# A change to a kernel

A Trainium2 kernel in raw Bass. Each change is traced through the code before it is run; then its result is given, and at the end why.

## The inputs

From the reference program:

~~~python
D_MODEL = 1024
BATCH = 1
SEQ = 256
DEPTH = 1
DEC_BATCH = 1
DEC_SEQ = 512
PAST_LEN = 128
RET_HEADS = 8
RET_DK = 64
RET_DV = 64
RET_WIDTH = RET_HEADS * RET_DV
RET_CHUNK = 128
ROPE_BASE = 10000.0
HG_HEADS = 4
HG_DK = 128
HG_DV = 128
HG_KDIM = HG_HEADS * HG_DK
HG_WIDTH = HG_HEADS * HG_DV
HG_CHUNK = 64
HG_SUB = 8
D_FF = 2816
CONV_W = 3
EPS = 1e-6
IN_SPLITS = (RET_HEADS * RET_DK, RET_HEADS * RET_DK, RET_WIDTH, RET_WIDTH,
             HG_KDIM, HG_KDIM, HG_KDIM, HG_WIDTH, HG_WIDTH, D_MODEL, D_MODEL)
D_IN = 2 * RET_HEADS * RET_DK + 2 * RET_WIDTH + 3 * HG_KDIM + 2 * HG_WIDTH + 2 * D_MODEL
F32 = jnp.float32
kernel_name = "hybrid_retention_hgrn2_convffn_encoder"
_drawn_inputs = setup_inputs
def setup_inputs(seed: int = 0) -> dict:
    key = jax.random.key(seed)
    ks = jax.random.split(key, 16)
    def dense(k, shape, fan_in):
        return jax.random.normal(k, shape, F32) * fan_in ** -0.5
    def gain(k, shape):
        return 1.0 + 0.02 * jax.random.normal(k, shape, F32)
    return {
        "x_prompt": jax.random.normal(ks[0], (BATCH, SEQ, D_MODEL), F32),
        "x_sample": jax.random.normal(ks[1], (DEC_BATCH, DEC_SEQ, D_MODEL), F32),
        "w_in": dense(ks[2], (DEPTH, D_MODEL, D_IN), D_MODEL),
        "lower_bounds": 0.1 * jax.random.normal(ks[3], (DEPTH + 1, 2, HG_KDIM), F32),
        "w_ret_norm": gain(ks[4], (DEPTH, RET_WIDTH)),
        "w_hg_norm": gain(ks[5], (DEPTH, HG_WIDTH)),
        "w_ret_up": dense(ks[6], (DEPTH, RET_WIDTH, D_MODEL), RET_WIDTH),
        "w_hg_up": dense(ks[7], (DEPTH, HG_WIDTH, D_MODEL), HG_WIDTH),
        "w_out": dense(ks[8], (DEPTH, D_MODEL, D_MODEL), D_MODEL),
        "norm_mix": gain(ks[9], (DEPTH, D_MODEL)),
        "norm_ffn": gain(ks[10], (DEPTH, D_MODEL)),
        "w_ffn_in": dense(ks[11], (DEPTH, D_MODEL, 2 * D_FF), D_MODEL),
        "conv_w": dense(ks[12], (DEPTH, CONV_W, D_FF), CONV_W),
        "conv_b": 0.01 * jax.random.normal(ks[13], (DEPTH, D_FF), F32),
        "w_ffn_down": dense(ks[14], (DEPTH, D_FF, D_MODEL), D_FF),
        "norm_final": gain(ks[15], (D_MODEL,)),
    }
def setup_inputs(seed=0):
    import zlib
    import numpy as np
    out = dict(_drawn_inputs(seed))
    spreads = {}
    factors = {'lower_bounds': 8.0,
     'w_ret_norm': 28.754,
     'w_hg_norm': 27.09,
     'norm_mix': 3.305,
     'norm_ffn': 14.338,
     'conv_b': 39.736,
     'norm_final': 8.191}
    for name, (base, spread) in spreads.items():
        noise = np.random.default_rng([zlib.crc32(name.encode()), seed]).standard_normal(out[name].shape)
        drawn = base * np.exp(spread * noise) if base else spread * noise
        out[name] = jnp.asarray(drawn.astype(out[name].dtype))
    for name, factor in factors.items():
        out[name] = (out[name] * factor).astype(out[name].dtype)
    return out
~~~

## The kernel

This version passes the check below. Parts that the changes do not touch are left out, as marked.

~~~python
from contextlib import ExitStack
import numpy as np
import concourse.bass as bass
from concourse import mybir
ALU = mybir.AluOpType
ACT = mybir.ActivationFunctionType
F32 = mybir.dt.float32
F32R = mybir.dt.float32r
U32 = mybir.dt.uint32
P = 128
D = 1024
KD = D // P
NS, NP = 512, 256
T = NS + NP
NT = T // P
GROUPS = ((0, NS), (NS, NP))
HEADS_R, DK_R = 8, 64
PAIRS = HEADS_R // 2
HEADS_H = 4
FF = 2816
NF = FF // P
EPS = 1e-6
STRIP = NS + 3 * P
UNIT = 1024
HALF = T // 2
HK = KD // 2
PIECE = UNIT // 2
U_MIX = 8
U_HG = U_MIX * HEADS_H
U_UP = U_HG + HEADS_H
U_O0 = U_UP + 3 * KD
U_O1 = U_O0 + 4
U_D = U_O1 + 4
UNITS = U_D
NQ = NF // 2
STAGES = ((0, 5, (0, 1)), (5, 9, (2, 3)), (9, 13, (4, 5)), (13, 17, (6, 7)), (17, 22, (8, 9, 10)))
A11, A12, S2, S1, S3, A22, S4 = range(7)
def taken(lo, hi):
    out = []
    for i in range(lo, hi):
        behind = i > lo
        if i == 0:
            out += [(0, A11), (0, A12), (1, A11), (1, A12), (0, S1), (0, S2), (0, S3)]
            continue
        if i == 1:
            out += [(0, A22), (0, S4), (1, S2), (1, S1), (1, S3)]
            continue
        out += [(i, A11)] + [(i - 1, A22)] * behind + [(i, A12)] + [(i - 1, S4)] * behind + [(i, S2), (i, S1), (i, S3)]
    return out + [(hi - 1, A22), (hi - 1, S4)]
DOWN = [(A11, A12, S2, S1, S3, S4, A22)] * 4 + [(A11, A12, S2, S1, S4, S3, A22)]
DEST = {A11: (0, 0), A12: (0, 0), S2: (0, 1), S1: (1, 1), S3: (1, 1), S4: (0, 1), A22: (1, 0)}
# ... lines 52 to 58 stand in the diff
for _d, (_lo, _hi, _qs) in enumerate(STAGES):
    for _f in taken(_lo, _hi) + [(down_pair(_q), _x) for _x in DOWN[_d] for _q in _qs]:
        ORD[_f], PLACE[_f], PIECES[_p], FREED[_p] = len(ORD), _p, _f, (True, len(ORD) + 1)
        _p += 1
PLACES = _p
# ... lines 64 to 71 stand in the diff
def loads_of(j):
    return sum(raw_of(i) == raw_of(j) for i in SEQ[:SEQ.index(j) + 1])
def sums_of(j):
    return sum(i > 0 and raw_of(i) == raw_of(j) for i in SEQ[:SEQ.index(j) + 1])
def prior_of(j):
# ... lines 77 to 82 stand in the diff
REGION = 4 * (AF + 14 * HK * HALF)
TILES2 = (0, 3, 1, 2, 4, 5)
HY = {0: 0, 3: 1, 1: 2, 2: 3, 4: 0, 5: 4}
PLAIN = -1
FORMS = [(0, PLAIN), (1, A22), (1, S1), (1, S3), (1, S2), (1, S4), (2, PLAIN), (3, PLAIN),
         (4, S1), (5, S1), (4, S2), (5, S2), (4, S3), (5, S3), (4, A22), (5, A22), (4, S4), (5, S4)]
FORMS_AT = {1: FORMS[0:1], 2: FORMS[1:4], 3: FORMS[4:7], 4: FORMS[7:8]}
SUMS = (S1, S3, S2, S4)
GATE_SUMS = (S3, S1, S2, S4)
FIRST_SUMS = (S1, S2, S3, A22)
V_MIX, V_FFN, V_GATE, V_CONV, V_LB = 0, 8, 16, 24, 24 + 4 * NF
V_N = V_LB + 16
LEVELS = [1 << i for i in range(9)]
JOBS = ["hoT", "roT", "diag", 1, 2, 4, "hgT", 8, 16, 32, 64, 128, 256, "hgPV", "rvT"]
MERGED = ["roT", "diag", 1, 2, 4, 8, 16, 32, 64]
MOVED = ["hoT", "hgT", 128, 256, "hgPV", "rvT"]
GATED = [0, 1, 2, 4, 5, 6, 3, 7]
def strided(ap, offset, dims):
    return bass.AP(tensor=ap.tensor, offset=ap.offset + offset, ap=[list(ap.ap[0])] + dims)
def facing(ap, s, t0, n):
    return strided(ap, t0, [[2 * s, n // (2 * s)], [T + s, 2], [1, s]])
def jobs_done(hd, job):
    return len(JOBS) * hd + JOBS.index(job) - 1
def merged_to(hd, job):
    return len(MERGED) * hd + MERGED.index(job)
def moved_to(hd, job):
    return len(MOVED) * hd + MOVED.index(job)
def after(eng, sem, value):
    if not isinstance(value, int) or value > 0:
        eng.wait_ge(sem, value)
def at(i):
    return bass.ds(i, 1)
def build(nc, x_s, x_p, units, pairs, vec, w_final, ident_d, masks_d, rot_d, strips_d, y_s, y_p):
    with ExitStack() as ctx:
        def sem(name):
            return ctx.enter_context(nc.semaphore(name))
        def persistent(name, shape, dtype=F32):
            return ctx.enter_context(nc.sbuf_tensor(name, shape, dtype))
        def region(*tensors):
            with ExitStack() as phase:
                return [phase.enter_context(nc.sbuf_tensor(n, s, d)) for n, s, d in tensors]
        raw = persistent("raw", [P, 2, UNIT])
        ring = persistent("ring", [P, 8, 2, PIECE], F32R)
        ident = persistent("ident", [P, P])
        vecs = persistent("vecs", [P, V_N])
        hn, x_in, xn, y32, junk = region(
            ("hn", [P, 2, KD, T], F32R),
            ("x_in", [P, NT, D], F32), ("xn0", [P, 2, D], F32), ("y32_0", [P, 2, D], F32), ("junk0", [P, D], F32))
        (_, oT, kdup, _, rot, masks, rgate, qsplit, otok, tree_t, tree_q, tree_k, qh, yc, pt, vT, hv, swp,
         sig, qT, klow, rv, strips, lb, lbt, hstat) = region(
            ("n0", [P, 2 * KD * T], F32),
            ("oT", [P, KD, T], F32), ("kdup", [P, 2, T], F32R), ("gap0", [P, 2048 - 2 * T], F32), ("rot", [P, 2, T], F32),
            ("masks", [P, 7, P], F32), ("rgate", [P, T], F32), ("qsplit", [P, 2, T], F32R), ("otok", [P, 2, T], F32),
            ("tree_t", [P, 4 * T], F32), ("tree_q", [P, 2, T], F32), ("tree_k", [P, 2, T], F32),
            ("qh", [P, T], F32), ("yc", [P, T], F32), ("pt", [P, 4 * NS + 2 * NP], F32),
            ("vT", [P, T], F32), ("hv", [P, T], F32), ("swp", [P, T], F32),
            ("sig", [P, 2, T], F32), ("qT", [P, T], F32), ("klow", [P, 2, T], F32R), ("rv", [P, T], F32),
            ("strips", [P, 2, STRIP], F32),
            ("lb", [P, 2, 8], F32), ("lbt", [P, 3, 8], F32), ("hstat", [P, 3, NT + 2 * NT], F32))
        _, osq, _, kT = region(
            ("d0", [P, 2 * KD * T + KD * T + 2048 + 2 * T + 7 * P + T], F32), ("osq", [P, 2, T], F32),
            ("d1", [P, 10 * T], F32), ("kT", [P, T], F32))
        *_, gated, _, _, tg = region(
            ("n1", [P, 2 * KD * T], F32),
            ("a0", [P, KD, T], F32), ("a1", [P, 2048], F32), ("a2", [P, 2, T], F32), ("a3", [P, 7, P], F32),
            ("a4", [P, T], F32), ("a5", [P, 2, T], F32), ("a6", [P, 2, T], F32),
            ("gated", [P, 2, KD, T], F32R), ("a7", [P, 256], F32), ("a8", [P, 2, T], F32), ("tg", [P, 2, T], F32))
        _, merged = region(("n2", [P, 2 * KD * T], F32), ("merged", [P, 2, KD, T], F32R))
        h, hxn, hy = region(("h", [P, NT, D], F32), ("hxn", [P, 2, D], F32), ("hy", [P, 6, KD, P], F32))
        _, gf, raw2, tb, u2, v2, cb, mid, ge, gs, af = region(
            ("b0", [P, NT, D], F32), ("gf", [P, 7, 2, 2, HALF], F32R), ("raw2", [P, 2, UNIT], F32), ("tb", [P, 2, PIECE], F32),
            ("u2", [P, 2, T], F32), ("v2", [P, T], F32), ("cb", [P, T], F32), ("mid", [P, HALF], F32),
            ("ge", [P, T], F32), ("gs", [P, 2, HALF], F32), ("af", [P, 7, 2, HK, HALF], F32R))
        _, raw3, tb3, _, gf3, wfin, junk2, hw = region(
            ("c0", [P, AF], F32), ("raw3", [P, 2, UNIT], F32), ("tb3", [P, PIECE], F32), ("c1", [P, PIECE], F32),
            ("gf3", [P, 7, 2, 1, HALF], F32R),
            ("wfin", [P, D], F32), ("junk2", [P, PIECE], F32), ("hw", [P, NT, D], F32))
        _, sums0 = region(("e0", [P, AF], F32), ("sums0", [P, 7, 2, HK, HALF], F32))
        _, stat = region(("f0", [P, REGION // 4], F32), ("stat", [P, 6, NT], F32))
        ps = ctx.enter_context(nc.psum_tensor("ps", [P, 8, 512], F32))
        psf = ps[:].rearrange("p b n -> p (b n)")
        x_ld = [sem(f"x_loaded{t}") for t in range(NT)]
        raw_ld = [sem("raw0_loaded"), sem("raw1_loaded")]
        vec_ld, mix_ld, strip_ld, fin_ld, out_st = sem("vec_loaded"), sem("mix_loaded"), sem("strip_loaded"), sem("fin_loaded"), sem("out_stored")
        h_ld = sem("h_loaded")
        hi_split, lo_split, unit_done = sem("hi_split"), sem("lo_split"), sem("unit_done")
        dfree = [sem("dense0_free"), sem("dense1_free")]
        sq_done, var_done, sd_done, xn_done, tr_done, y_done, yhi_done, ylo_done = (
            sem(n) for n in ("sq_done", "var_done", "sd_done", "xn_done", "tr_done", "y_done", "yhi_done", "ylo_done"))
        seeded = sem("root_seeded")
        lb_max, lb_exp = sem("lb_max"), sem("lb_exp")
        sg, sc = sem("sigmoid_done"), sem("sigmoid_used")
        vt_done, swap_done, rot_done = sem("vT_done"), sem("swap_done"), sem("rotary_done")
        kq_hi, kq_lo = sem("ret_hi"), sem("ret_lo")
        rs, rp, rpv, ro = sem("ret_scores"), sem("ret_decayed"), sem("ret_pv"), sem("ret_out")
        qk_done, q_up, k_up, yc_done = sem("qk_done"), sem("q_updated"), sem("k_updated"), sem("yc_done")
        mj, mg, mv = sem("mixer_job"), sem("mixer_merged"), sem("mixer_moved")
        sqh, veps, sdh, normed, ghi, glo = (
            sem(n) for n in ("head_sq", "head_var", "head_sd", "head_normed", "gated_hi", "gated_lo"))
        upf, m32, mhi, mlo = sem("up_free"), sem("merged32"), sem("merged_hi"), sem("merged_lo")
        w_done, h_up = sem("wout_done"), sem("h_updated")
        c_done, conv_done, gelu_done, g32_done, g_hi, g_lo = (
            sem(n) for n in ("centre_done", "conv_done", "gelu_done", "g32_done", "g_hi", "g_lo"))
        pu_ld = [sem(f"pair_u_loaded{b}") for b in range(3)]
# ... lines 187 to 192 stand in the diff
        c11_dn, c22_dn, c12_dn = sem("c11_done"), sem("c22_done"), sem("c12_done")
        dn, out_rdy, out_rdy0 = sem("down_done"), sem("out_ready"), sem("out_first_half_ready")
        gs_done = sem("gates_combined")
        half_sq, half_var, root_done, weighed = sem("half_squares"), sem("half_variance"), sem("root_inverted"), sem("out_weighed")
        raws, seconds = (raw, raw2, raw3), (tb[:, 0, :], tb[:, 1, :], tb3[:])
        def source(i, x):
            r = raws[raw_of(i)]
            if i == 0 and x in FIRST:
                return FIRST[x]
            return {A11: r[:, 0, 0:PIECE], A12: r[:, 0, PIECE:UNIT], S4: r[:, 1, PIECE:UNIT], S3: r[:, 1, 0:PIECE],
                    S1: r[:, 0, 0:PIECE], S2: seconds[raw_of(i)], A22: seconds[raw_of(i)]}[x]
        FIRST = {S1: sums0[:, A22, 0, :, 2 * P:3 * P], S2: sums0[:, S4, 1, :, 2 * P:3 * P], A22: sums0[:, S4, 0, :, 2 * P:3 * P]}
        def place_of(i, x, a):
            place = ring[:, PLACE[i, x] % 8, a, :]
            return place.rearrange("p (a n) -> p a n", a=HK) if i == 0 and x in FIRST else place
        def await_place(eng, p):
            product, count = FREED[p - 8]
            eng.wait_ge(fdone if product else unit_done, count)
        def pieces(t):
            return t.rearrange("p (a n) -> p a n", a=2)
        BANK_A, BANK_C = (0, 6), 7
        def sum_weights(pool, j, x):
            b = raw_of(j)
# ... lines 216 to 222 stand in the diff
                pool.wait_ge(t_sum[S3][b], 16 * sums_of(j))
                out, block = second, r[:, 1, 0:PIECE]
            elif x == S1:
                pool.wait_ge(pu_ld[b], 16 * loads_of(j))
                pool.wait_ge(flo, ORD[j, A11] + 1)
                out, block = r[:, 0, 0:PIECE], v[:, 0:PIECE]
            else:
                pool.wait_ge(flo, ORD[j, S2] + 1)
                out, block = second, u[:, PIECE:UNIT]
            pool.dma_start(out, block, accum_op=ALU.add).then_inc(t_sum[x][b], 16)
        def gate_place(q, x, b):
            return gf3[:, x, b, 0, :] if q == LAST_Q else gf[:, x, b, q % 2, :]
        GATE = {A11: ge[:, 0:HALF], A12: cb[:, 0:HALF], A22: cb[:, HALF:T], S3: gs[:, 0, :], S2: gs[:, 1, :],
                S1: ge[:, HALF:T], S4: ge[:, 0:HALF]}
        def down_bank(hi, x, t):
            return 2 + t if x in ON_A else (5, BANK_A[hi % 2], 1)[t]
        def down_base(d):
            return 2 * NT + 21 * d
        def early(t):
            return slice(0, PIECE) if t < 3 else slice(PIECE, D)
        def late(t):
            return slice(PIECE, D) if t < 3 else slice(0, PIECE)
        def bank_e(i):
            return 2 if i == 1 else 1
        def token_blocks(c):
            t = c + 3
            second = (sums0[:, A22, 1, :, 2 * P:3 * P], hy[:, 1, 0:HK], hy[:, 5, 0:HK])[c]
            return hy[:, HY[c], 0:HK], hy[:, HY[c], HK:KD], hy[:, HY[t], 0:HK], hy[:, HY[t], HK:KD], second
        def form_source(o, x):
            t = TILES2[o]
            if x == PLAIN:
                return hy[:, HY[t]].rearrange("p (a k) n -> p a k n", a=2)
            a11, a12, a21, a22, second = token_blocks(t - 3)
            return {S2: a11, S4: a12, S3: a21, A22: a22, S1: second}[x]
        def form_place(o, x, b):
            t = TILES2[o]
            cols = slice((t % 3) * P, (t % 3 + 1) * P)
            return af[:, A11:A12 + 1, b, :, cols] if x == PLAIN else af[:, x, b, :, cols]
        def combine_tokens(eng, c, x, done, base):
            a11, a12, a21, a22, second = token_blocks(c)
            if x == S1:
                ins = eng.tensor_tensor(second, a21, a22, ALU.subtract)
            elif x == S3:
                eng.wait_ge(done, base + 1)
                ins = eng.tensor_tensor(a21, a11, a21, ALU.subtract)
            elif x == S2:
                eng.wait_ge(done, base + 2)
                ins = eng.tensor_tensor(a11, second, a11, ALU.subtract)
            else:
                eng.wait_ge(done, base + 3)
                ins = eng.tensor_tensor(a12, a12, a11, ALU.add)
            ins.then_inc(done, 1)
        blk = ctx.enter_context(nc.Block())
        @blk.sync
        def _(sp):
            def load(n, parity):
                after(sp, lo_split, n - 1)
                src = units[n] if isinstance(n, int) else units[at(n), :, :].rearrange("a p n -> (a p) n")
                sp.dma_start(raw[:, parity, :], src).then_inc(raw_ld[parity], 16)
            xs = x_s.rearrange("(t p) d -> t p d", p=P)
            xp = x_p.rearrange("(t p) d -> t p d", p=P)
            for t in range(NT):
                sp.dma_start(x_in[:, t, :], xs[t] if t < 4 else xp[t - 4]).then_inc(x_ld[t], 16)
            def mixer_loads(hd):
                for u in range(U_MIX):
                    load(hd * U_MIX + u, u % 2)
                    if u == 5:
                        after(sp, rp, 12 * hd)
                        src = strips_d[hd] if isinstance(hd, int) else strips_d[at(hd), :, :].rearrange("a p n -> (a p) n")
                        sp.dma_start(strips[:].rearrange("p a n -> p (a n)"), src).then_inc(strip_ld, 16)
            mixer_loads(0)
            with sp.Fori(1, HEADS_H) as hd:
                mixer_loads(hd)
            with sp.Fori(U_HG // 2, (U_O0 + 4) // 2) as i:
                load(2 * i, 0)
                load(2 * i + 1, 1)
            sp.wait_ge(unit_done, U_O0)
            sp.dma_start(h[:, 0:4, :], x_s.rearrange("(t p) d -> p t d", p=P)).then_inc(h_ld, 16)
            sp.dma_start(h[:, 4:6, :], x_p.rearrange("(t p) d -> p t d", p=P)).then_inc(h_ld, 16)
            with sp.Fori((U_O0 + 4) // 2, U_D // 2) as i:
                load(2 * i, 0)
                load(2 * i + 1, 1)
            for j in SEQ:
                b, prior = raw_of(j), prior_of(j)
                if j == 0:
                    sp.wait_ge(lo_split, U_D)
                elif j == 1:
                    sp.wait_ge(w_done, 2 * NT)
                elif prior is None:
                    sp.wait_ge(fdone, ORD[NF - 1, A11] + 1)
# ... lines 313 to 325 stand in the diff
            yp = y_p.rearrange("(t p) d -> t p d", p=P)
            for t in range(NT):
                sp.wait_ge(out_rdy0, t + 1)
                sp.wait_ge(out_rdy, t + 1)
                sp.dma_start(ys[t] if t < 4 else yp[t - 4], hw[:, t, :]).then_inc(out_st, 16)
            sp.wait_ge(out_st, 16 * NT)
        @blk.scalar
        def _(act):
            act.dma_start(vecs[:], vec).then_inc(vec_ld, 16)
            act.dma_start(ident[:], ident_d).then_inc(vec_ld, 16)
            def split_hi(n, slot):
                after(act, raw_ld[slot % 2], 8 * (n - slot % 2) + 16)
                after(act, unit_done, n - 3)
                act.activation(ring[:, 2 * slot:2 * slot + 2, 0, :], pieces(raw[:, slot % 2, :]), ACT.Copy).then_inc(hi_split, 1)
            def square(src, t, base, out):
                act.drain()
                act.activation(out, src, ACT.Square, accum_out=stat[:, 0, t:t + 1]).then_inc(sq_done, 1)
            def sqrt(t, base):
                act.wait_ge(var_done, base + t + 1)
                act.activation(stat[:, 2, t:t + 1], stat[:, 1, t:t + 1], ACT.Sqrt).then_inc(sd_done, 1)
            def norm_hi(t, base, y):
                act.wait_ge(y_done, base + t + 1)
                act.activation(hn[:, 0, :, t * P:(t + 1) * P], y[:, t % 2, :].rearrange("p (k n) -> p k n", k=KD),
                               ACT.Copy).then_inc(yhi_done, 1)
            act.wait_ge(seeded, 1)
            act.activation(hstat[:, 1, 0:1], hstat[:, 0, 0:1], ACT.Sqrt)
            for t in range(-3, NT):
                if t + 3 < NT:
                    act.wait_ge(x_ld[t + 3], 16)
                    square(x_in[:, t + 3, :], t + 3, 0, junk[:])
                if 0 <= t + 2 < NT:
                    sqrt(t + 2, 0)
                if t >= 0:
                    norm_hi(t, 0, y32)
                if t in (0, 1):
                    split_hi(t, t)
            act.wait_ge(yhi_done, NT)
            act.wait_ge(ylo_done, NT)
            act.dma_start(rot[:], rot_d).then_inc(mix_ld, 16)
            act.dma_start(masks[:], masks_d).then_inc(mix_ld, 16)
            act.wait_ge(lb_max, 1)
            act.activation(lbt[:, 0:2, :], lb[:], ACT.Exp).then_inc(lb_exp, 1)
            def dense(u):
                return ps[:, 2 * (u % 2):2 * (u % 2) + 2, :].rearrange("p b n -> p (b n)")[:, 0:T]
            def pair(j):
                return ps[:, 4 + 2 * (j % 2):6 + 2 * (j % 2), :].rearrange("p b n -> p (b n)")
            def sigmoid(n, i, u):
                act.wait_ge(unit_done, n + 1)
                after(act, sc, i - 2)
                ins = act.activation(sig[:, u % 2, :], dense(u), ACT.Sigmoid)
                ins.then_inc(sg, 1)
                return ins
            def free_dense(u):
                act.drain().then_inc(dfree[u % 2], 1)
            def copy_y(hd, level):
                i = level.bit_length() - 1
                act.wait_ge(k_up, 9 * hd + 1 + i)
                act.wait_ge(mj, jobs_done(hd, "diag" if i == 0 else LEVELS[i - 1]))
                act.activation(strided(yc[:], 0, [[2 * level, T // (2 * level)], [level, 2], [1, level]]),
                               facing(tree_k[:], level, 0, T), ACT.Copy).then_inc(yc_done, 1)
            def swap(hd, u, i):
                act.wait_ge(unit_done, U_MIX * hd + u + 1)
                after(act, rot_done, 2 * hd + i)
                for q in range(4):
                    to = (q ^ 1) * 32
                    ins = act.activation(swp[to:to + 32, :], dense(u)[q * 32:q * 32 + 32, :], ACT.Copy)
                ins.then_inc(swap_done, 1)
            def turn_v(hd, u, job_before):
                act.wait_ge(unit_done, U_MIX * hd + u + 1)
# ... lines 395 to 516 left out
            def hi_piece(i, x):
                if x in (A11, A12):
                    act.wait_ge(pu_ld[raw_of(i)], 16 * loads_of(i))
                elif x == S4:
                    act.wait_ge(pv_ld[raw_of(i)], 16 * loads_of(i))
                elif i == 0:
                    act.wait_ge(first_sum, FIRST_SUMS.index(x) + 1)
                else:
                    act.wait_ge(t_sum[x][raw_of(i)], 16 * sums_of(i))
                p = PLACE[i, x]
# ... lines 527 to 529 left out
            def hi_upto(p):
                for q in range(hi_next[0], min(p, PLACES - 1) + 1):
                    hi_piece(*PIECES[q])
# ... lines 533 to 553 left out
            def first_copy(i):
                act.wait_ge(fdone, ORD[i, A11] + 1)
# ... lines 556 to 558 left out
            def second_copy(i):
                act.wait_ge(fdone, ORD[i, S2] + 1)
# ... lines 561 to 563 left out
            def third_copy(i):
                act.wait_ge(fdone, ORD[i, S3] + 1)
# ... lines 566 to 568 left out
            def centre(i):
                act.wait_ge(fdone, ORD[i, A22] + 1)
# ... lines 571 to 576 left out
                w, b = vecs[:, V_CONV + NF + i:V_CONV + NF + i + 1], vecs[:, V_CONV + 3 * NF + i:V_CONV + 3 * NF + i + 1]
# ... lines 578 to 583 left out
            def gate_hi(i):
                q = i // 2
                act.wait_ge(g32_done, i + 1)
                for x in GATES[:1] if i % 2 == 0 else GATES[1:]:
                    if x in GATE_SUMS:
                        act.wait_ge(gs_done, 4 * q + GATE_SUMS.index(x) + 1)
                    if q == LAST_Q:
                        act.wait_ge(fdone, ORD[NF - 1, S4] + 1)
                    elif q >= 2:
                        act.wait_ge(fdone, ORD[down_pair(q - 2), x] + 1)
# ... lines 594 to 609 left out
            hi_form(4, A22)
            act.wait_ge(flo, ORD[0, S1] + 1)
            hi_form(5, A22)
            hi_upto(BASE + 7)
            hi_form(4, S4)
            act.wait_ge(flo, ORD[0, A22] + 1)
# ... lines 616 to 619 left out
            for d, (lo, hi, qs) in enumerate(STAGES):
                for i in range(lo, hi):
                    hi_upto(PLACE[i, A11] + 6)
                    if i > 1:
                        first_copy(i)
                    if i > lo:
                        hi_upto(PLACE[i - 1, A22] + 6)
                        centre(i - 1)
                    hi_upto(PLACE[i, A12] + 6)
                    if i > lo:
                        hi_upto(PLACE[i - 1, S4] + 6)
                    hi_upto(PLACE[i, S2] + 6)
# ... lines 632 to 635 left out
                    hi_upto(PLACE[i, S1] + 6)
                    hi_upto(PLACE[i, S3] + 6)
                    if i > 0:
                        third_copy(i)
                    if i > lo and i < NF - 1:
                        gate_hi(i - 1)
                hi_upto(PLACE[hi - 1, A22] + 6)
                centre(hi - 1)
                hi_upto(PLACE[hi - 1, S4] + 6)
                if hi == NF:
                    gate_hi(NF - 2)
                    gelu(hi - 1)
                    gate_hi(NF - 1)
                for n, x in enumerate(DOWN[d]):
                    hi_upto(PLACE[down_pair(qs[-1]), x] + 6)
                    if n == 1 and hi < NF:
                        gelu(hi - 1)
                    if n == 2 and hi < NF:
                        gate_hi(hi - 1)
                    if hi == NF and n == 2:
                        act.wait_ge(fdone, ORD[NF - 1, S4] + 1)
# ... lines 657 to 681 left out
        def _(dve):
# ... lines 683 to 807 left out
            def update(hd, s):
# ... lines 809 to 823 left out
                if s < 128:
                    two = strided(tree_t[:], c, [[nb, 2], [2, nb // 2], [1, 2]])
                    dve.tensor_tensor(strided(tree_t[:], totals(2 * s), [[nb // 2, 2], [1, nb // 2]]),
                                      two[:, :, :, 0], two[:, :, :, 1], ALU.mult)
# ... lines 828 to 967 left out
            def lo_piece(i, x):
                dve.wait_ge(fhi, ORD[i, x] + 1)
                dve.tensor_tensor(place_of(i, x, 1), source(i, x), place_of(i, x, 0).bitcast(F32), ALU.subtract).then_inc(flo, 1)
            lo_next = [BASE]
            def lo_upto(p):
                for q in range(lo_next[0], min(p, PLACES - 1) + 1):
                    lo_piece(*PIECES[q])
# ... lines 975 to 1000 left out
            def join_first(i):
                dve.wait_ge(fdone, ORD[i, A12] + 1)
# ... lines 1003 to 1005 left out
            def join_last(i):
                dve.wait_ge(fdone, ORD[i, S4] + 1)
                dve.wait_ge(p12_cp, i + 1)
                dve.tensor_tensor(v2[:, 0:HALF], ps[:, BANK_C, 0:HALF], mid[:], ALU.subtract).then_inc(c12_dn, 1)
            def join_third(i):
                dve.wait_ge(fdone, ORD[i, S3] + 1)
                dve.wait_ge(p13_cp, i + 1)
                dve.tensor_tensor(v2[:, HALF:T], ps[:, BANK_C, 0:HALF], v2[:, HALF:T], ALU.subtract).then_inc(c22_dn, 1)
            def conv(i):
                dve.wait_ge(c_done, i + 1)
                for tap, to, frm in ((0, 1, 0), (2, 0, 1)):
                    for c0, w in GROUPS:
                        cs = cb[:, c0 + to:c0 + to + w - 1]
                        ins = dve.scalar_tensor_tensor(
                            out=cs, in0=u2[:, i % 2, c0 + frm:c0 + frm + w - 1],
                            scalar=vecs[:, V_CONV + tap * NF + i:V_CONV + tap * NF + i + 1], in1=cs,
# ... lines 1022 to 1036 left out
            def gate_sums(i):
# ... lines 1038 to 1041 left out
                dve.tensor_tensor(GATE[S1], ge[:, HALF:T], GATE[A22], ALU.subtract).then_inc(gs_done, 1)
# ... lines 1043 to 1045 left out
                dve.wait_ge(g_lo, gate_form(q, A11))
# ... lines 1047 to 1052 left out
            def down_sums(d, hi, qs, x, tiles):
# ... lines 1054 to 1056 left out
                for t in tiles:
                    if t == 2 and not last:
                        dve.wait_ge(fdone, ORD[down_pair(qs[-1]), x] + 1)
# ... lines 1060 to 1082 left out
            lo_form(4, A22)
            lo_form(5, A22)
            lo_upto(BASE + 8)
            lo_form(4, S4)
            dve.wait_ge(flo, ORD[0, S2] + 1)
# ... lines 1088 to 1090 left out
            for d, (lo, hi, qs) in enumerate(STAGES):
                for i in range(lo, hi):
                    lo_upto(PLACE[i, A11] + 5)
                    if i > lo:
                        lo_upto(PLACE[i - 1, A22] + 5)
                    lo_upto(PLACE[i, A12] + 5)
                    if i > 0:
                        join_first(i)
                    if i > lo:
                        lo_upto(PLACE[i - 1, S4] + 5)
                        join_last(i - 1)
                        conv(i - 1)
                    lo_upto(PLACE[i, S2] + 5)
                    lo_upto(PLACE[i, S1] + 5)
                    if i > lo:
                        gate(i - 1)
                    lo_upto(PLACE[i, S3] + 5)
# ... lines 1108 to 1110 left out
                        gate_sums(i - 1)
                    if i > lo and i < NF - 1:
                        gate_lo(i - 1)
                lo_upto(PLACE[hi - 1, A22] + 5)
                lo_upto(PLACE[hi - 1, S4] + 5)
                join_last(hi - 1)
                if hi == NF:
                    gate_lo(NF - 2)
                    conv(hi - 1)
                    gate(NF - 1)
                    gate_lo(NF - 1, GATES[1:3])
                    gate_sums(NF - 1)
                    gate_lo(NF - 1, GATES[3:])
                for n, x in enumerate(DOWN[d]):
                    if hi < NF or n < 6:
                        lo_upto(PLACE[down_pair(qs[-1]), x] + 5)
                    if hi < NF:
                        down_sums(d, hi, qs, x, range(3))
                        if n == 0:
                            conv(hi - 1)
                        elif n == 1:
                            gate(hi - 1)
                        elif n == 2:
                            gate_lo(hi - 1)
                        continue
                    if n < 6:
                        down_sums(d, hi, qs, x, range(3))
                    if n == 2:
                        dve.wait_ge(fin_ld, 16)
                        for t in range(3):
                            dve.tensor_tensor(hw[:, t, early(t)], h[:, t, early(t)], wfin[:, early(t)], ALU.mult).then_inc(weighed, 1)
                    elif n == 3:
                        dve.wait_ge(half_sq, 3)
                        dve.tensor_scalar(stat[:, 5, 0:3], stat[:, 4, 0:3], 1.0 / D, EPS, ALU.mult, ALU.add).then_inc(half_var, 1)
                    elif x == S4:
                        dve.drain()
                        for t in range(3):
                            dve.tensor_tensor(hw[:, t, late(t)], h[:, t, late(t)], wfin[:, late(t)], ALU.mult).then_inc(weighed, 1)
                        dve.wait_ge(sq_done, 2 * NT + 3)
                        dve.wait_ge(half_var, 1)
                        dve.scalar_tensor_tensor(out=stat[:, 1, 0:3], in0=stat[:, 0, 0:3], scalar=1.0 / D, in1=stat[:, 5, 0:3],
                                                 op0=ALU.mult, op1=ALU.add).then_inc(var_done, 1)
                        dve.wait_ge(sd_done, 2 * NT + 1)
                        dve.reciprocal(stat[:, 3, 0:3], stat[:, 2, 0:3]).then_inc(root_done, 1)
                        dve.wait_ge(root_done, 1)
                        for t in range(3):
                            dve.tensor_scalar(hw[:, t, late(t)], hw[:, t, late(t)], stat[:, 3, t:t + 1], None, ALU.mult).then_inc(out_rdy, 1)
                    elif x == S3:
                        dve.drain()
                        for t in range(3, NT):
                            dve.tensor_tensor(hw[:, t, early(t)], h[:, t, early(t)], wfin[:, early(t)], ALU.mult).then_inc(weighed, 1)
                        dve.wait_ge(half_sq, NT)
                        dve.tensor_scalar(stat[:, 5, 3:NT], stat[:, 4, 3:NT], 1.0 / D, EPS, ALU.mult, ALU.add).then_inc(half_var, 1)
            for t in range(3, NT):
                down_sums(d, hi, qs, A22, (t - 3,))
                dve.drain()
                dve.tensor_tensor(hw[:, t, late(t)], h[:, t, late(t)], wfin[:, late(t)], ALU.mult).then_inc(weighed, 1)
                dve.wait_ge(sq_done, 2 * NT + t + 1)
                dve.wait_ge(half_var, 2)
                dve.tensor_scalar(stat[:, 1, t:t + 1], stat[:, 0, t:t + 1], 1.0 / D, stat[:, 5, t:t + 1], ALU.mult,
                                  ALU.add).then_inc(var_done, 1)
                dve.wait_ge(sd_done, 2 * NT + 1 + t - 3 + 1)
                dve.reciprocal(stat[:, 3, t:t + 1], stat[:, 2, t:t + 1]).then_inc(root_done, 1)
                dve.wait_ge(root_done, 1 + t - 3 + 1)
                dve.tensor_scalar(hw[:, t, late(t)], hw[:, t, late(t)], stat[:, 3, t:t + 1], None, ALU.mult).then_inc(out_rdy, 1)
        @blk.gpsimd
        def _(pool):
            def blocks(t):
                return t.rearrange("p (a n) -> p a n", a=HK)
            r = raws[raw_of(0)]
# ... lines 1181 to 1186 stand in the diff
            pool.tensor_tensor(FIRST[S2], b22, FIRST[S1], ALU.add).then_inc(first_sum, 1)
            pool.tensor_tensor(b12, b22, b12, ALU.add).then_inc(first_sum, 1)
            pool.wait_ge(first_sum, 2)
            pool.tensor_tensor(FIRST[A22], b21, FIRST[S2], ALU.add).then_inc(first_sum, 1)
# ... lines 1191 to 1197 stand in the diff
            def transposes(src, bank, t, base):
                pe.wait_ge(xn_done, base + t + 1)
                for k in range(KD):
                    ins = pe.transpose(ps[:, bank + k // 4, (k % 4) * P:(k % 4 + 1) * P],
                                       src[:, t % 2, k * P:(k + 1) * P], ident[:])
                ins.then_inc(tr_done, 1)
            pe.wait_ge(vec_ld, 32)
            def first_transposes(t):
                if t >= 2:
                    pe.wait_ge(y_done, t - 1)
                transposes(xn, 4 + 2 * (t % 2), t, 0)
            for t in range(4):
                first_transposes(t)
            def passes(out, piece, w0, w1, m, mt, cols, start, stop, stationary_w=True):
                for i, (a, b) in enumerate(((0, 0), (0, 1), (1, 0))):
                    w = ring[:, piece, a, w0:w1]
                    x = m[:, b, mt, cols[0]:cols[1]]
                    ins = pe.matmul(out, w if stationary_w else x, x if stationary_w else w,
                                    start=start and i == 0, stop=stop and i == 2)
                return ins
            def part(n, slot, bank, i):
                if i == 0:
                    pe.wait_ge(lo_split, n + 1)
                (c0, w), ks = (GROUPS[0], range(2 * i, 2 * i + 2)) if i < 4 else (GROUPS[1], range(4 * (i - 4), 4 * (i - 4) + 4))
                for k in ks:
                    ins = passes(ps[:, bank + (i >= 4), 0:w], 2 * slot + k // HK, k % HK * P, k % HK * P + P, hn, k, (c0, c0 + w),
                                 k == 0, k == KD - 1)
                if i == 5:
                    ins.then_inc(unit_done, 1)
            def banks(j):
                return 4 + 2 * (j % 2)
            def score(pr, i):
                a, m = divmod(i, 6)
                c0, w = GROUPS[m // 4]
                if i >= 2:
                    pe.wait_ge(rp, 12 * pr + i - 1)
                pe.matmul(ps[:, 4 + i % 2, 0:w], kdup[:, a, m * P:(m + 1) * P], qsplit[:, a, c0:c0 + w],
                          start=True, stop=False)
                pe.matmul(ps[:, 4 + i % 2, 0:w], klow[:, a, m * P:(m + 1) * P], qsplit[:, a, c0:c0 + w],
                          start=False, stop=True).then_inc(rs, 1)
            def values(pr, i):
                a, m = divmod(i, 6)
                c0, w = GROUPS[m // 4]
                pe.wait_ge(rp, 12 * pr + i + 1)
                for c in range(w // P):
                    col = c * P + 64 * a
                    ins = pe.matmul(ps[:, 6 + m // 4, col:col + 64], pt[:, (i % 4) * NS + c * P:(i % 4) * NS + (c + 1) * P],
                                    rv[:, m * P + 64 * a:m * P + 64 * a + 64], start=a == 0 and m in (0, 4) and c == 0,
                                    stop=m in (3, 5), skip_group_check=True)
                ins.then_inc(rpv, 1)
            def retention_start(pr):
                pe.wait_ge(kq_lo, pr + 1)
                pe.wait_ge(mv, moved_to(pr, "rvT"))
                score(pr, 0)
                score(pr, 1)
            def retention_part(pr, i):
                values(pr, i)
                if i + 2 < 12:
                    score(pr, i + 2)
            def job(hd, what, first=False):
                j = JOBS.index(what)
                b = banks(j)
                if j == 0:
                    pe.wait_ge(rp, 12 * hd)
                elif j == 1:
                    pe.wait_ge(ro, hd)
                elif first and j < 4:
                    pe.wait_ge(y_done, NT)
                elif JOBS[j - 2] in MERGED:
                    pe.wait_ge(mg, merged_to(hd, JOBS[j - 2]))
# ... lines 1268 to 1375 left out
            def rows(n, k2, m, mt, t, bank, start, stop):
                return passes(ps[:, bank, :], 2 * n % 8 + k2, 0, PIECE, m, mt, (t * P, (t + 1) * P), start, stop, stationary_w=False)
# ... lines 1378 to 1415 left out
            def product(i, x, bank, first):
                p = PLACE[i, x] % 8
                pe.wait_ge(flo, ORD[i, x] + 1)
# ... lines 1419 to 1423 left out
            def pair_end(i):
                pe.wait_ge(p13_cp, i + 1)
                product(i, A22, BANK_A[i % 2], False)
# ... lines 1427 to 1429 left out
            def ffn(lo, hi, d):
                for i in range(lo, hi):
                    bank = BANK_A[i % 2]
                    if i == 0:
                        pe.wait_ge(h_up, NT + 4)
                        pe.wait_ge(fylo, FORMS.index((3, PLAIN)) + 1)
                        product(0, A11, bank, True)
                        product(0, A12, bank_e(0), True)
                        second_transposes(NT - 1)
                        product(1, A11, BANK_A[1], True)
# ... lines 1440 to 1445 left out
                    if i > 1:
                        product(i, A11, bank, True)
                    if i > lo:
                        if i == 1:
                            pe.wait_ge(fylo, FORMS.index((5, A22)) + 1)
# ... lines 1451 to 1475 left out
            def down(hi, qs, d):
                order, base, q0, q1 = DOWN[d], down_base(d), qs[0], qs[-1]
                for n, x in enumerate(order):
                    last = d == len(STAGES) - 1 and n == 6
                    steps = [(q, t) for t in range(3) for q in qs] if last else [(q, t) for q in qs for t in range(3)]
                    for q, t in steps:
                        if t == 0:
                            pe.wait_ge(flo, ORD[down_pair(q), x] + 1)
                            pe.wait_ge(g_lo, gate_form(q, x))
                        if q == q0:
                            if x == A11 and t == 0:
# ... lines 1487 to 1491 left out
                            elif x in (S2, S1, S3, S4, A22):
                                before = {S2: A11, S1: A12, S3: S2, S4: S1, A22: S3}[x]
                                pe.wait_ge(h_up, base + 3 * order.index(before) + t + 1)
                        p = PLACE[down_pair(q), x] % 8
                        for j, (a, b) in enumerate(((0, 0), (0, 1), (1, 0))):
                            ins = pe.matmul(ps[:, down_bank(hi, x, t), :], gate_place(q, x, b)[:, t * P:(t + 1) * P],
                                            ring[:, p, a, :], start=q == q0 and j == 0 and x in (A11, A12, S1),
# ... lines 1499 to 1524 left out
def _units(w_in, w_ret_up, w_hg_up, w_out, w_ffn_in, w_ffn_down):
    def cols(w, c0):
        return w[:, c0:c0 + P].reshape(KD, P, P).transpose(1, 0, 2).reshape(P, UNIT)
    def rows(w, k, half):
        return w[2 * k * P:2 * (k + 1) * P, 512 * half:512 * half + 512].reshape(2, P, 512).transpose(1, 0, 2).reshape(P, UNIT)
# ... lines 1530 to 1539 left out
    pairs = [np.stack([cols(w_ffn_in, f * P), cols(w_ffn_in, FF + f * P)]) for f in range(NF)]
    pairs += [np.stack([rows(w_ffn_down, q, 0), rows(w_ffn_down, q, 1)]) for q in range(NQ)]
    return np.stack(out), np.stack(pairs)
def kernel(**inputs):
# ... lines 1544 to 1552 left out
    units, pairs = _units(a["w_in"][0], a["w_ret_up"][0], a["w_hg_up"][0], a["w_out"][0], a["w_ffn_in"][0], a["w_ffn_down"][0])
    arrays = {
        "x_s": a["x_sample"][0], "x_p": a["x_prompt"][0], "units": units, "pairs": pairs,
# ... lines 1556 to 1565 left out
~~~

## The check

Each version is built for the chip and then run in the instruction-level simulator with its race detector on. The run must end, and the outputs must be finite and agree with the reference within bounds. A version can fail by a data race, a semaphore race, a deadlock, NaN or inf, wrong values, a read of memory that it has not written, or a refusal by the build. The simulator fills memory that was never written with NaN and refuses most reads of bytes that still belong to an earlier tile. The race detector takes semaphore waits and drains, with what follows from them, as order. Queue order serves between TensorE's matmuls and transposes, except in the row-tile case below; on another engine it does not order a compute instruction's write after an earlier compute instruction's read, whatever the distance. It also counts as data races, when nothing orders them, two engines on one PSUM bank and 32-partition quadrant, reads included; two matmuls from different row tiles of one tiling mode into one bank and quadrant; and two Pool instructions in which different Q7 cores both read or both write the same 16 partitions, the cores being counted from each operand's start partition. A wait on an engine's compute instruction covers its earlier compute instructions. Most reads of SBUF or PSUM bytes last written under another tensor's name are refused, padding included.

## Change 1, to the kernel above

~~~diff
--- before.py
+++ after.py
@@ -52,7 +52,7 @@
 ON_A = (A11, S2, S3, A22)
 def down_pair(q):
     return NF + q
-ORD, PLACE, FREED, PIECES, SEQ, SUMMED = {}, {}, {}, {}, [], []
+ORD, PLACE, FREED, PIECES, SEQ = {}, {}, {}, {}, []
 for _p in range(2 * U_D):
     FREED[_p] = (False, _p // 2 + 1)
 _p = 2 * U_D
@@ -64,8 +64,6 @@
 BASE = 2 * U_D
 for _lo, _hi, _qs in STAGES:
     SEQ += list(range(_lo, _hi)) + [down_pair(_q) for _q in _qs]
-    SUMMED += [(_i, _x) for _i in range(_lo, _hi) for _x in (S3, S2, S1, A22)]
-    SUMMED += [(down_pair(_q), _x) for _xs in ((S3, S2), (S1,), (A22,)) for _q in _qs for _x in _xs]
 LAST_Q = NQ - 1
 def raw_of(j):
     return 2 if j == down_pair(LAST_Q) else SEQ.index(j) % 2
@@ -77,6 +75,17 @@
     here = [i for i in SEQ[:SEQ.index(j)] if raw_of(i) == raw_of(j)]
     return here[-1] if here else None
 GATES = (A11, A12, A22, S3, S2, S1, S4)
+def ready(j, x):
+    prior = prior_of(j)
+    if x == S1:
+        return ORD[j, A11] - 5
+    if x == A22:
+        return ORD[j, S2] - 5
+    three = (ORD[prior, S3] - 5 if prior is not None else ORD[NF - 1, A11] if j > 1 else 0) + 2
+    if x == S3:
+        return three
+    return max(three + 2.5, ORD[j, A11] - 6)
+SUMMED = sorted(((_j, _x) for _j in SEQ[1:] for _x in (S3, S2, S1, A22)), key=lambda f: ready(*f))
 def gate_form(q, x):
     return 7 * q + GATES.index(x) + 1
 AF = NT * D + 7 * 2 * 2 * HALF + 2 * UNIT + 2 * PIECE + 2 * T + T + T + HALF + T + T
@@ -187,6 +196,7 @@
         pv_ld = [sem(f"pair_v_loaded{b}") for b in range(3)]
         fhi, flo, fdone, first_sum = sem("piece_hi"), sem("piece_lo"), sem("product_done"), sem("first_weights_combined")
         sec_ld = [sem(f"second_loaded{b}") for b in range(3)]
+        pw_ld = [sem(f"pair_b12_loaded{b}") for b in range(3)]
         t_sum = {x: [sem(f"weights{x}_summed{b}") for b in range(3)] for x in (S1, S2, S3, A22)}
         s_done, s_last, fyhi, fylo = sem("tokens_combined"), sem("last_tokens_combined"), sem("forms_hi"), sem("forms_lo")
         p1_cp, p12_cp, p13_cp = sem("first_copied"), sem("second_copied"), sem("third_copied")
@@ -216,7 +226,7 @@
             r, second = raws[b], seconds[b]
             u, v = pairs[j, 0], pairs[j, 1]
             if x == S3:
-                pool.wait_ge(pv_ld[b], 16 * loads_of(j))
+                pool.wait_ge(pw_ld[b], 16 * loads_of(j))
                 out, block = r[:, 1, 0:PIECE], v[:, PIECE:UNIT]
             elif x == S2:
                 pool.wait_ge(sec_ld[b], 16 * sums_of(j))
@@ -313,13 +323,16 @@
                 else:
                     sp.wait_ge(flo, max(ORD[prior, A12], ORD[prior, S1]) + 1)
                 sp.dma_start(raws[b][:, 0, :], pairs[j, 0]).then_inc(pu_ld[b], 16)
+                if prior is not None:
+                    sp.wait_ge(flo, ORD[prior, S3] + 1)
+                sp.dma_start(raws[b][:, 1, 0:PIECE], pairs[j, 1][:, 0:PIECE]).then_inc(pw_ld[b], 16)
                 if j > 0:
                     if prior is not None:
                         sp.wait_ge(flo, ORD[prior, A22] + 1)
                     sp.dma_start(seconds[b], pairs[j, 0][:, 0:PIECE]).then_inc(sec_ld[b], 16)
                 if prior is not None:
-                    sp.wait_ge(flo, max(ORD[prior, S3], ORD[prior, S4]) + 1)
-                sp.dma_start(raws[b][:, 1, :], pairs[j, 1]).then_inc(pv_ld[b], 16)
+                    sp.wait_ge(flo, ORD[prior, S4] + 1)
+                sp.dma_start(raws[b][:, 1, PIECE:UNIT], pairs[j, 1][:, PIECE:UNIT]).then_inc(pv_ld[b], 16)
             sp.wait_ge(fdone, ORD[NF - 1, S4] + 1)
             sp.dma_start(wfin[:], w_final).then_inc(fin_ld, 16)
             ys = y_s.rearrange("(t p) d -> t p d", p=P)
@@ -1181,6 +1194,7 @@
             b11, b21, b12, b22 = (blocks(r[:, a, b * PIECE:b * PIECE + PIECE]) for a in range(2) for b in range(2))
             pool.wait_ge(mlo, KD)
             pool.wait_ge(pu_ld[raw_of(0)], 16)
+            pool.wait_ge(pw_ld[raw_of(0)], 16)
             pool.wait_ge(pv_ld[raw_of(0)], 16)
             pool.tensor_tensor(FIRST[S1], b12, b11, ALU.add).then_inc(first_sum, 1)
             pool.wait_ge(first_sum, 1)
@@ -1191,7 +1205,7 @@
             pool.wait_ge(y_done, NT + 2)
             for x in SUMS:
                 combine_tokens(pool, 0, x, s_done, 0)
-            for j, x in SUMMED[4:]:
+            for j, x in SUMMED:
                 sum_weights(pool, j, x)
         @blk.tensor
         def _(pe):
~~~

### Trace

1. The hunks, in diff order.
 - `SUMMED` leaves the initial tuple of globals.
 - The per-stage filling of `SUMMED` in the `STAGES` loop is removed.
 - A function `ready(j, x)` is added. `SUMMED` becomes all `(j, x)` for `SEQ[1:]`, x in S3, S2, S1, A22, sorted by that key.
 - Three semaphores `pw_ld[b]` are added.
 - The S3 sum on Pool waits on `pw_ld[b]` instead of `pv_ld[b]`.
 - SP splits the load of `raws[b][:, 1, :]` into columns 0:PIECE (`pw_ld`, after prior S3) and PIECE:UNIT (`pv_ld`, after prior S4). The first half is issued before the `seconds[b]` load.
 - Pool's first block also waits on `pw_ld[raw_of(0)]`.
 - Pool iterates `SUMMED` rather than `SUMMED[4:]`. Since j = 0 is no longer in the list, the slice goes.

2. Load of the low V half. The new DMA writes `raws[b][:, 1, 0:PIECE]`. Earlier users of these bytes under the prior pair are the S3 sum (in place), the S2 sum (`block = r[:, 1, 0:PIECE]`), and the S3 splits on ACT and DVE. Does `flo >= ORD[prior, S3] + 1` cover the S2 sum's DMA read? In `taken`, S2 stands before S3 for i >= 1. In every `DOWN` tuple S2 also precedes S3. Pieces go through `lo_piece` in ORD order, so `flo` past S3 implies `flo` past S2, whose `hi_piece` waited for the full `t_sum[S2]`. The read has completed. For prior 0 the readers are the Pool tensor ops; `first_sum >= 3` stands behind (0, S3). That closes it.

3. Load of the high V half. Its bytes `raws[b][:, 1, PIECE:UNIT]` are read in place only by S4 for j > 0, since the S3 sum takes `v[:, PIECE:UNIT]` from DRAM. SP waits `flo >= ORD[prior, S4] + 1`. For j = 0, b22 is read by Pool's S2 and S3 sums, and (0, S4) at ORD 8 lies after (0, S2) at 5 and (0, S3) at 6. Ordered.

4. Counts. Each of `pu_ld`, `pw_ld`, `pv_ld` rises by 16 once per pair on its buffer, so `16 * loads_of(j)` is the right target. For j = 0 all three are 16, matching the three Pool waits. S4 in `hi_piece` still waits `pv_ld`, which now covers exactly the half it reads. `sec_ld` is untouched: one load per j > 0, against `sums_of(j)`.

5. SP order for deadlock. The sequence per j is pu, pw (prior S3), second (prior A22), pv (prior S4). S3 precedes A22 of the same pair in every list, so the new wait before the second load asks for nothing beyond what the A22 wait asks already. No new cycle arises on SP alone.

6. The Pool order is what the sort decides. First the ORD numbers. `len(ORD)` is evaluated before the assignment, so the first piece gets 0. From `taken(0, 5)`: (0,A11) 0, (0,A12) 1, (1,A11) 2, (1,A12) 3, (0,S1) 4, (0,S2) 5, (0,S3) 6, (0,A22) 7, (0,S4) 8, (1,S2) 9, (1,S1) 10, (1,S3) 11, then (2,A11) 12, (1,A22) 13, (2,A12) 14, (1,S4) 15, (2,S2) 16.

7. Keys for j = 1. `SEQ` begins 0, 1, with `raw_of` 0 and 1, so `prior_of(1)` is None.
 - S1: ORD[1,A11] - 5 = 2 - 5 = -3.
 - S3: `three` takes the innermost else, as `j > 1` is false: 0 + 2 = 2.
 - S2: max(2 + 2.5, 2 - 6) = 4.5.
 - A22: ORD[1,S2] - 5 = 9 - 5 = 4.
 Keys for j = 2, prior 0: S3 = 6 - 5 + 2 = 3; S2 = max(5.5, 12 - 6) = 6; S1 = 7; A22 = 16 - 5 = 11.
 The sorted list therefore starts (1,S1), (1,S3), (2,S3), (1,A22), (1,S2), ... The A22 sum of pair 1 stands before its S2 sum.

8. Is that inversion harmless? The A22 branch is the final else of `sum_weights`: `pool.wait_ge(flo, ORD[j, S2] + 1)`, here `flo >= 10`. `flo` rises by one per `lo_piece`, in PIECES order. The tenth increment is `lo_piece(1, S2)`, which waits `fhi >= 10`. Its `hi_piece(1, S2)` takes the last branch, as i is not 0: `act.wait_ge(t_sum[S2][1], 16 * sums_of(1))`, i.e. 16. Only `sum_weights(pool, 1, S2)` issues the DMA that increments `t_sum[S2][1]` for the first time, and it follows in Pool's program behind the blocked wait. No later increment can stand in: every sum comes from the same Pool stream.

9. Does Pool reach that wait? (1,S1) needs `pu_ld[1]` and `flo >= 3`; the pieces 0 to 2 need no weight sum. (1,S3) needs `pw_ld[1] >= 16`, issued after `w_done`. (2,S3) needs `pw_ld[0] >= 32`, whose load waits `flo >= 7`; pieces 4 to 6 need `first_sum` 1 to 3, raised earlier by Pool. So nothing printed holds Pool before (1,A22), and there it stays. ACT stops at (1,S2), DVE behind it, and PE and SP in turn.

10. Other pairs, briefly. For j = 2 the keys run S3 3, S2 6, S1 7, A22 11, with S2 ahead of A22. The case j = 1 differs because its A11 is pulled forward to ORD 2 and it has no prior, while the constant of `three` gives 4.5. A single inversion suffices. The new DMAs use contiguous row halves like the existing `pairs[j, 0][:, 0:PIECE]` load, and a few more semaphores lie within the 256 on the core, of which some are reserved; no refusal follows.

11. Weighing. The split loads and their waits hold up. The sorted list, however, puts a wait for consumed S2 weights ahead of the DMA that makes those weights, in one in-order stream. The cycle does not depend on timing, so every schedule should stop at pair 1 before any output is stored. The forecast is a deadlock.

Verdict before the run: it deadlocks (chance of passing: 3 in 100).

### Result

The version deadlocked.

~~~text
DeadlockException: Deadlock detected!
simulate(): machine quiescent with 33 timeline(s) still parked — deadlock:
  core 0 I-1250: parked on SemWait { wait: SyncWait { sync_type: semaphore, id: 186, ant_name: Some("weights2_summed1"), wait_mode: sem_ge_imm, wait_value: Some(16), wait_reg: None }, receive_overhead_ns: 4 }
  core 0 I-225: parked on SemWait { wait: SyncWait { sync_type: semaphore, id: 173, ant_name: Some("piece_lo"), wait_mode: sem_ge_imm, wait_value: Some(11), wait_reg: None }, receive_overhead_ns: 0 }
  core 0 I-3496: parked on SemWait { wait: SyncWait { sync_type: semaphore, id: 172, ant_name: Some("piece_hi"), wait_mode: sem_ge_imm, wait_value: Some(10), wait_reg: None }, receive_overhead_ns: 7 }
  core 0 I-4941: parked on SemWait { wait: SyncWait { sync_type: semaphore, id: 173, ant_name: Some("piece_lo"), wait_mode: sem_ge_imm, wait_value: Some(10), wait_reg: None }, receive_overhead_ns: 8 }
  core 0 I-8104: parked on SemWait { wait: SyncWait { sync_type: semaphore, id: 173, ant_name: Some("piece_lo"), wait_mode: sem_ge_imm, wait_value: Some(10), wait_reg: None }, receive_overhead_ns: 29 }
[cut]
~~~

## Trying a fix

Step 8 found this fault: "weights2_summed1" is `t_sum[S2][1]`, parked below 16, and piece_hi 10 and piece_lo 10 are the rest of its cycle. The list of waits is cut. A repair must keep each pair's A22 key behind its S2 key.

~~~diff
--- before.py
+++ after.py
@@ -81,5 +81,5 @@
         return ORD[j, A11] - 5
     if x == A22:
-        return ORD[j, S2] - 5
+        return max(ORD[j, S2] - 5, ready(j, S2) + 0.5)
     three = (ORD[prior, S3] - 5 if prior is not None else ORD[NF - 1, A11] if j > 1 else 0) + 2
     if x == S3:
~~~

The key of (1, A22) becomes 5, behind (1, S2) at 4.5 and before (2, S2) at 6; every other A22 key already exceeds its bound. Recounting the keys against the printed load waits finds no sum behind one that needs it, d10 included. The remaining risk is the wait before the first-half load of pair 2, since (2, S3) still precedes (1, S2), and a race hidden by the deadlock. Both look small. Chance of passing: 87 in 100.

The patched version passed the check.

The run confirms that placing (1, S2) ahead of (1, A22) breaks the cycle of waits and that no race the simulator finds lay behind it; the patched version was not run on a chip. The patch cures the fault: only pair 1's A22 key moves, from 4 to 5, and the sort and the split loads stay whole. It gives up only that earlier place. The split loads were not tested alone.

## Why change 1 failed

Within one in-order stream, a wait may not precede the instruction on which its increment depends. Pool's loop calls `sum_weights` item by item with its wait inside, and the sort put (1, A22) at 4 ahead of (1, S2) at 4.5. Before the change the list named S3, S2, S1, A22 for each pair, so a pair's S2 always came before its A22. A chip would hang too (not run): the Trainium skill's "Debugging Trainium Hangs" lists unsatisfiable semaphore waits as a cause.

The trace in hindsight. The forecast was right. Steps 7 and 8 decided it.

Step 10 is false where it explains the exception: "differs because its A11 is pulled forward to ORD 2". The A11 term is 2 - 6 = -4 and loses the `max`; the 4.5 is 2 + 2.5, against ORD[1, S2] - 5 = 4. The missing prior, also named there, is what sets `three` to 2.

Step 9 argued that Pool gets past (1,S1), (1,S3) and (2,S3) partly over left-out lines; the parked waits fit that. The split loads in steps 2 to 5 stay in the patched version, whose pass bears them out for the simulator.

To carry over. When a hand-written issue order is replaced by a sort on estimated keys, check over the whole list, and with care for the items where defaults stand in for a missing predecessor, that no producer sorts behind an instruction whose wait depends on it in the same stream.
